# A change to a kernel

A Trainium2 kernel in raw Bass. Each change is traced through the code before it is run; then its result is given, and at the end why.

## The inputs

From the reference program:

~~~python
D_MODEL = 1024
BATCH = 1
SEQ = 256
DEPTH = 1
MEM_LEN = 256
N_BRANCH = 3
MIX_W = D_MODEL // 2
CONV_K = 3
SB_HEADS = 8
SB_HEAD_DIM = MIX_W // SB_HEADS
SB_BLOCK = 128
RET_HEADS = 4
RET_HEAD_DIM = MIX_W // RET_HEADS
RET_CHUNK = 128
XA_HEADS = 4
XA_HEAD_DIM = D_MODEL // XA_HEADS
D_FF = 4 * D_MODEL
ROPE_BASE = 10000.0
EPS = 1e-6
SPLIT_POINTS = tuple(MIX_W * i for i in range(1, 11))
IN_COLS = 10 * MIX_W + N_BRANCH * D_MODEL
DEPTH_2 = 2
N_A_LAYERS = DEPTH_2 // 2
N_B_LAYERS = DEPTH_2 - N_A_LAYERS
DN_ALPHA = (2 * DEPTH_2) ** 0.25
DN_BETA = (8 * DEPTH_2) ** -0.25
SSD_EXPAND = 2
SSD_D_INNER = SSD_EXPAND * D_MODEL
SSD_HEAD_DIM = 64
SSD_N_HEADS = SSD_D_INNER // SSD_HEAD_DIM
SSD_N_GROUPS = 8
SSD_HEADS_PER_GROUP = SSD_N_HEADS // SSD_N_GROUPS
SSD_D_STATE = 128
SSD_CONV = 4
SSD_CHUNK = 128
SSD_GN = SSD_N_GROUPS * SSD_D_STATE
SSD_CONV_DIM = SSD_D_INNER + 2 * SSD_GN
SSD_IN_DIM = 2 * SSD_D_INNER + 2 * SSD_GN + SSD_N_HEADS
SSD_DT_MIN = 0.001
def setup_inputs(seed=0):
    out = dict(first_inputs(seed))
    for name, value in second_inputs(seed + 1).items():
        if name != "x":
            out[name + "_2"] = value
    return out
def setup_inputs(seed=0):
    import zlib
    import numpy as np
    out = dict(_drawn_inputs(seed))
    spreads = {}
    factors = {'b_gate': 8.0,
     'conv_b': 5.17,
     'ret_norm_g': 8.0,
     'norm_xa_g': 8.0,
     'norm_mem_g': 8.0,
     'norm_mlp_g': 3.18,
     'ssd_conv_b_2': 5.761,
     'ssd_D_2': 3.034,
     'ssd_norm_g_2': 7.69,
     'kv_norm_g_2': 8.0,
     'q_norm_g_2': 8.0,
     'ffn_conv_b_2': 6.644}
    for name, (base, spread) in spreads.items():
        noise = np.random.default_rng([zlib.crc32(name.encode()), seed]).standard_normal(out[name].shape)
        drawn = base * np.exp(spread * noise) if base else spread * noise
        out[name] = __import__('jax').numpy.asarray(drawn.astype(out[name].dtype))
    for name, factor in factors.items():
        out[name] = (out[name] * factor).astype(out[name].dtype)
    return out
~~~

## The kernel

This version passes the check below. Parts that the changes do not touch are left out, as marked.

~~~python
import math
from contextlib import ExitStack
import concourse.bass as bass
import numpy as np
from concourse import mybir
F32 = mybir.dt.float32
F32R = mybir.dt.float32r
I32 = mybir.dt.int32
ALU = mybir.AluOpType
ACT = mybir.ActivationFunctionType
AX_X = mybir.AxisListType.X
P = 128
T = 256
NT = T // P
D = 1024
KD = D // P
MIX = D // 2
# ... lines 18 to 34 left out
MLP_GROUPS = D_FF // 256
FFN_GROUPS = FFN // 256
# ... lines 37 to 60 left out
    last = groups - 1
# ... lines 62 to 64 left out
C_IDENT, C_TRI, C_BIG, C_MASK, C_INVF, C_END = 0, 128, 256, 384, 768, 800
# ... lines 66 to 92 left out
class Plan:
    def __init__(self):
        self.units, self.at = [], {}
        self.drains, self.fills = [0] * 8, [0] * 8
        self.use = {}
        self.turn, self.summed = 0, 0
    def unit(self, key, w, k0, kt, c0, n):
        assert key not in self.at, key
        self.at[key] = len(self.units)
        self.units.append((w.rearrange("(k p) n -> p k n", p=P)[:, k0:k0 + kt, c0:c0 + n], kt, n))
    def gemm(self, key, unit, bank=None):
        if bank is None:
            bank, self.turn = self.turn, (self.turn + 1) % 4
        assert key not in self.use, key
        self.use[key] = (bank, self.drains[bank], ("unit", self.at[unit]))
        self.drains[bank] += 1
    def small(self, key, bank):
        assert key not in self.use, key
        self.use[key] = (bank, self.drains[bank], ("fill", self.fills[bank]))
        self.drains[bank] += 1
        self.fills[bank] += 1
    def early(self, key):
        bank, self.turn = self.turn, (self.turn + 1) % 4
        self.small(key, bank)
    def named(self, key, bank, signal, value):
        assert key not in self.use, key
        self.use[key] = (bank, self.drains[bank], (signal, value))
        self.drains[bank] += 1
    def sums(self, name, last, banks):
        wide = last[0] == last[1]
        early = 0
        for t in range(NT):
            for c in range(2):
                key = name + (c, t) if isinstance(name, tuple) else (name, c, t)
                if (c, t) == (1, 1) or not wide and c == 0 or not wide and t == 1:
                    self.gemm(key, last[c], banks[2 * c + t])
                else:
                    early += 1
                    self.named(key, banks[2 * c + t], "bank_summed", self.summed + early)
        self.summed += early
    def sums_by_tile(self, name, units, banks):
        wide = len(units) == 1
        for t in range(NT):
            for c in range(2):
                key = name + (c, t) if isinstance(name, tuple) else (name, c, t)
                if (c, t) == (1, 1) or t == 1 and not wide:
                    self.gemm(key, units[0 if wide else c], banks[2 * c + t])
# ... lines 140 to 145 stand in the diff
                self.small((name, t, c), banks[2 * c + t])
    def transposes(self, name, count, banks):
        for j in range(count):
            self.small((name, j), banks[j])
def plan(w):
    p = Plan()
    w_in = w["w_in"][0]
    p.small("g_mix", 3)
    p.transposes("h1", 4, (4, 5, 6, 7))
    SQ, SK, SV, RET, CB, CC, CH, GATE = (MIX * j for j in (3, 4, 5, 6, 0, 1, 2, 10))
    for name, col in (("sq", SQ), ("sk", SK)):
        for j in range(2):
            p.unit((name, j), w_in, 0, KD, col + 256 * j, 256)
            p.gemm((name, j), (name, j))
# ... lines 160 to 181 left out
    for name, col, j in (("cc", CC, 0), ("ch", CH, 0), ("cc", CC, 1), ("ch", CH, 1), ("cb", CB, 0), ("cb", CB, 1)):
        sb_slot(slot)
        p.unit((name, j), w_in, 0, KD, col + 256 * j, 256)
        p.gemm((name, j), (name, j))
        slot += 1
    step = 0
    for n in range(3):
        for hf in range(2):
            for g in range(3):
                if step == 1:
                    p.transposes("rT", 4, (4, 5, 6, 7))
                if 0 <= step - 2 < RET_HEADS:
                    p.small(("rs", step - 2), 4 + step % 2)
                if step == 3:
                    p.small(("ro", 0), 6)
# ... lines 197 to 210 stand in the diff
            for c in range(2):
                p.unit((name, k, c), weights, 4 * k, 4, 512 * c, 512)
        p.sums(name, [(name, kchunks - 1, c) for c in range(2)], banks)
    quad("wo", w["w_o"][0], 2, (0, 1, 2, 3))
    p.turn = 0
    for j in range(4):
        p.unit(("xk", j), w["w_xkv"][0], 0, KD, 256 * j, 256)
        p.gemm(("xk", j), ("xk", j))
    for c in range(2):
        if c == 1:
            p.transposes("h2", 4, (4, 5, 6, 7))
        for k in range(2):
            p.unit(("xv", c, k), w["w_xkv"][0], 4 * k, 4, D + 512 * c, 512)
# ... lines 224 to 380 left out
def build(nc, w, out):
    plan_ = plan(w)
    use, at, units = plan_.use, plan_.at, plan_.units
    ctx = ExitStack()
    with ctx:
        def sb(name, shape, dt=F32):
            return ctx.enter_context(nc.sbuf_tensor(name, shape, dt))
        def sem(name):
            return ctx.enter_context(nc.semaphore(name))
# ... lines 390 to 394 left out
        h_hi, h_lo = h_both[:, 0], h_both[:, 1]
        r_hi, r_lo = sb("r_hi", [P, KD, T], F32R), sb("r_lo", [P, KD, T], F32R)
        cst = sb("cst", [P, C_END])
        pv = sb("pv", [P, 5 * P])
        row_dt, row_alog, row_d = sb("row_dt", [P, SSD_HEADS]), sb("row_alog", [P, SSD_HEADS]), sb("row_d", [P, SSD_HEADS])
        row_kv, row_q = sb("row_kv", [P, KV_RANK]), sb("row_q", [P, Q_RANK])
        rows = sb("rows", [P, 2, D])
# ... lines 402 to 418 left out
        def room(off, *shape):
            n = int(np.prod(shape))
            assert off + n <= ARENA, (off, n)
            v = arena[:, off:off + n]
            if len(shape) == 2:
                v = v.rearrange("p (a b) -> p a b", a=shape[0])
            return v
        ident, tri, mask3, invf = cst[:, C_IDENT:C_TRI], cst[:, C_TRI:C_BIG], cst[:, C_MASK:C_INVF], cst[:, C_INVF:C_END]
# ... lines 427 to 429 left out
        row_ret = room(2688, MIX)
        sqT, svN = room(3200, 4, T), room(5248, NT, MIX)
        skT = [room(4224, 4, T), room(9344, 4, T)]
        rN = [room(6272 + 1024 * r, NT, MIX) for r in range(4)]
        uT = room(10368, 4, T + 2)
        ccT = [room(11400 + 512 * b, 2, T) for b in range(2)]
        S0 = 12424
        sb_t = [room(S0 + TRI * b, TRI) for b in range(2)]
        sb_p = [room(S0 + TRI * (2 + b), TRI) for b in range(2)]
        sb_l = room(S0 + TRI * 4, TRI)
        sb_a = [room(S0 + TRI * (5 + b), TRI) for b in range(2)]
        rqT, rkT, ropet = room(S0, 4, T), room(S0 + 1024, 4, T), room(S0 + 2048, 2, MIX)
# ... lines 442 to 450 stand in the diff
        xs = room(8320, NT, D)
        zeros = room(0, P)
        hN = room(10368, NT, D)
        kT, vN, qT = room(0, KD, T), room(2048, NT, D), room(4096, KD, T)
        xp = [room(6144 + 512 * b, NT, T) for b in range(2)]
        xpT = [room(7168 + 512 * b, 2, T) for b in range(2)]
# ... lines 457 to 463 left out
        yN = [room(12288 + 1024 * b, NT, MIX) for b in range(2)]
# ... lines 465 to 476 left out
        landed = [sem(f"landed{i}") for i in range(SLOTS)]
        hi_split, lo_split = sem("hi_split"), sem("lo_split")
        hi_begun = sem("hi_begun")
        unit_used = sem("unit_used")
        bank_summed = sem("bank_summed")
        filled = [sem(f"filled{i}") for i in range(8)]
        drained = [sem(f"drained{i}") for i in range(8)]
        x_in = [sem(f"x_in{t}") for t in range(NT)]
        ident_in = sem("ident_in")
        cst_in, cst_a_in, pv_in = sem("cst_in"), sem("cst_a_in"), sem("pv_in")
        mem_in, small_in, pos_in = sem("mem_in"), sem("small_in"), sem("pos_in")
        row_in = [sem(f"row_in{s}") for s in range(2)]
        act_step, dve_step = sem("act_step"), sem("dve_step")
        pool_step = sem("pool_step")
        x_hi = sem("x_hi")
        conv_lo, merged_lo, up_lo, f_lo, f_tap = (sem(n) for n in ("conv_lo", "merged_lo", "up_lo", "f_lo", "f_tap"))
        g_mix_in, squared = sem("g_mix_in"), sem("squared")
        x_scaled = [sem(f"x_scaled{t}") for t in range(NT)]
        first_in, first_hi, zeroed = sem("first_in"), sem("first_hi"), sem("zeroed")
        ms_ready, rstd_ready = sem("ms_ready"), sem("rstd_ready")
        normed = sem("normed")
        row_landed = [sem(f"row_landed{i}") for i in range(SSD_RING)]
# ... lines 499 to 504 stand in the diff
        residual_in = sem("residual_in")
        dt_sum, dt_log, dta_ready, cum_row = sem("dt_sum"), sem("dt_log"), sem("dta_ready"), sem("cum_row")
        s_conv, s_silu, xdt_ready, s_w, ssd_y, y_done = (sem(n) for n in ("s_conv", "s_silu", "xdt_ready", "s_w", "ssd_y", "y_done"))
        z_tanh, sk_zeroed = sem("z_tanh"), sem("sk_zeroed")
        lat_ready, q_roped, m_max, m_exp, m_p, m_o = (sem(n) for n in ("lat_ready", "q_roped", "m_max", "m_exp", "m_p", "m_o"))
        sin_arg, sin_done, stored = (sem(n) for n in ("sin_arg", "sin_done", "stored"))
# ... lines 511 to 513 left out
        def wait_bank(eng, key):
            b, _, (kind, n) = use[key]
            if kind == "unit":
                eng.wait_ge(unit_used, n + 1)
            elif kind == "fill":
                eng.wait_ge(filled[b], n + 1)
            else:
                eng.wait_ge({"sb_av": sb_av, "ssd_y": ssd_y, "m_o": m_o, "bank_summed": bank_summed}[kind], n)
            return bank[b]
        def wait_drained(eng, key):
            b, n, _ = use[key]
            eng.wait_ge(drained[b], n + 1)
# ... lines 526 to 530 left out
        def pair(b, n=2):
            return b[:, 0:n * T].rearrange("p (a t) -> p a t", a=n)
# ... lines 533 to 539 left out
        def _(sp):
            x_tiles = w["x"][0].rearrange("(t p) n -> p t n", p=P)
            sp.dma_start(xn[:, 0, :], x_tiles[:, 0, :]).then_inc(x_in[0], 16)
            def decay_row(h):
# ... lines 544 to 550 left out
                sp.dma_start(dec[h % SSD_RING], decay_rows[h, :].partition_broadcast(P)).then_inc(row_landed[h % SSD_RING], 16)
# ... lines 552 to 555 left out
            for u, (src, kt, n) in enumerate(units):
# ... lines 557 to 565 left out
                if u >= SLOTS:
                    sp.wait_ge(unit_used, u - SLOTS + 1)
# ... lines 568 to 580 left out
        def _(pool):
            def row(slot, vector):
                pool.dma_start(rows[:, slot, :], vector.partition_broadcast(P)).then_inc(row_in[slot], 16)
# ... lines 584 to 601 left out
            blocks = [(0, 0, w["ssd_conv_w_2"].rearrange("a j (c p) -> (a j c) p", p=P)),
                      (3, 8, w["ffn_conv_b_2"].rearrange("a (c p) -> (a c) p", p=P)),
                      (4, 0, w["b_gate"].rearrange("a n (c p) -> (a n c) p", p=P)),
# ... lines 605 to 611 left out
            pool.dma_start(cst[:, C_TRI:], w["constants"][:, C_TRI:]).then_inc(cst_in, 16)
            for blk, r0, src in blocks:
                pool.dma_start(pvraw[r0:r0 + src.shape[0], blk, :], src).then_inc(pv_in, 16)
            pos = w["positions_2"][0].rearrange("(t p o) -> p t o", p=P, o=1)
            for t in range(NT):
                pool.dma_start(pos_i[:, t:t + 1], pos[:, t, :]).then_inc(pos_in, 16)
# ... lines 618 to 634 stand in the diff
            after_norm(2)
            row(0, w["ln_mix_g_2"][0])
            rsqrt_tiles()
            after_norm(3)
            pool.wait_ge(cum_row, 1)
            pool.dma_start(decay_rows[:, :], crow[:, :]).then_inc(rows_stored, 16)
# ... lines 641 to 668 left out
        def _(act):
# ... lines 670 to 674 left out
            def chain(ins):
                mark(ins)
                act.wait_ge(act_step, steps[0])
            def split(u):
                _, kt, n = units[u]
                act.wait_ge(landed[u % SLOTS], landings[u])
                A(whi[u % SLOTS][:, 0:kt * n], raw[u % SLOTS][:, 0:kt * n], ACT.Copy).then_inc(hi_split, 1)
            def hi():
                if nxt[0] < n_units:
                    split(nxt[0])
                nxt[0] += 1
            def hi_half(i):
                _, kt, n = units[nxt[0]]
# ... lines 688 to 691 left out
            def part(dst, src):
                A(dst, src, ACT.Copy).then_inc(x_hi, 1)
                parts[0] += 1
            def part_bank(dst, key, n=2):
                part(dst, pair(wait_bank(act, key), n))
            def copy_bank(dst, key, src):
                b = wait_bank(act, key)
                A(dst, src(b), ACT.Copy).then_inc(drained[use[key][0]], 1)
# ... lines 700 to 702 left out
            def scaled_part_bank(dst, key, col):
                b = wait_bank(act, key)
                for ct in range(2):
                    A(dst[:, ct, :], b[:, T * ct:T * ct + T], ACT.Copy, scale=pv[:, col + ct:col + ct + 1]).then_inc(x_hi, 1)
                    parts[0] += 1
            act.dma_start(xn[:, 1, :], w["x"][0].rearrange("(t p) n -> p t n", p=P)[:, 1, :]).then_inc(x_in[1], 16)
            act.dma_start(ident, w["constants"][:, C_IDENT:C_TRI]).then_inc(ident_in, 16)
# ... lines 710 to 725 left out
            for name in ("sq", "sk"):
                for j in range(2):
# ... lines 728 to 730 left out
                    else:
                        b = wait_bank(act, (name, j))
                        A(skT[0][0:64, 2 * j:2 * j + 2, :], pair(b)[0:64], ACT.Copy)
                        A(skT[1][64:P, 2 * j:2 * j + 2, :], pair(b)[64:P], ACT.Copy).then_inc(drained[use[(name, j)][0]], 1)
# ... lines 735 to 745 left out
            for k in range(14):
                if k:
                    hi()
                if k < SB_HEADS:
# ... lines 750 to 753 left out
                    A(t_, t_, ACT.Ln, bias=1.0).then_inc(sb_ln, 1)
# ... lines 755 to 766 left out
                if k in (8, 10):
                    copy_bank(ccT[(k - 8) // 2], ("cc", (k - 8) // 2), pair)
                if k == 12:
                    wait_drained(act, ("cb", 0))
                    part(r_hi[:, 0:2, :], ccT[0])
            wait_drained(act, ("cb", 1))
            part(r_hi[:, 2:4, :], ccT[1])
            nc.scalar.preload_act_table_set("sigmoid_and_others")
            step = 0
            for n in range(3):
                for hf in range(2):
                    for g in range(3):
                        if step == 1:
                            for j in range(4):
# ... lines 781 to 811 stand in the diff
            for c in range(2):
                hi()
                if c == 1:
                    xT_parts("h2", r_hi)
                hi()
                for t in range(NT):
                    copy_bank(vN[:, t, 512 * c:512 * c + 512], ("xv", c, t), lambda b: b[:, :])
            nc.scalar.preload_act_table_set("exp_and_others")
            for k in range(XA_HEADS + 3):
                if k < XA_HEADS:
                    hi()
                    copy_bank(qT[:, 2 * k:2 * k + 2, :], ("xq", k), pair)
                if k == XA_HEADS:
                    part_bank(h_hi[:, 2 * (k - 3):2 * (k - 3) + 2, :], ("xo", k - 3))
                if 1 <= k <= XA_HEADS:
# ... lines 827 to 832 left out
                    e.then_inc(drained[use[("xs", i)][0]], 1)
# ... lines 834 to 847 left out
            def mlp_group(g):
                if g == MLP_GROUPS - 1:
                    b = wait_bank(act, ("up", g))
                    A(up_r[g % 3], pair(b), ACT.Relu).then_inc(drained[use[("up", g)][0]], 1)
# ... lines 852 to 885 left out
            A(dtv[:, :, :], dtv[:, :, :], ACT.Ln, bias=1.0).then_inc(dt_log, 1)
# ... lines 887 to 896 left out
            for m in range(16):
# ... lines 898 to 906 left out
                for ct in range(2):
                    A(scv[m % 2][:, ct, :], b[:, T * ct:T * ct + T], ACT.Identity, scale=pv[:, 96 + tile + ct:97 + tile + ct],
                      bias=pv[:, 520 + tile + ct:521 + tile + ct])
                A(spad[m % 2][:, :, 3:3 + T], pair(b), ACT.Copy).then_inc(drained[use[key][0]], 1)
# ... lines 911 to 921 left out
            def decay(h):
# ... lines 923 to 925 left out
                A(d[:, T:TRI], d[:, T:TRI], ACT.Exp, bias=negcum[:, 1, 0, h:h + 1]).then_inc(s_exp, 1)
            for u in range(SSD_UNITS):
                for n, (what, h) in enumerate(SSD_STEPS[SSD_PER_UNIT * u:SSD_PER_UNIT * (u + 1)]):
                    if n == 1:
                        if u in (2, 4, 6, 8):
                            for t in range(NT):
                                key, c = ("zz", u // 2 - 1, t), MIX * (u // 2 - 1)
                                b = wait_bank(act, key)
                                A(szN[:, t, c:c + MIX], b[:, :], ACT.Tanh, scale=0.5).then_inc(z_tanh, 1)
# ... lines 935 to 1084 left out
        def _(dve):
# ... lines 1086 to 1091 left out
            def chain(ins):
                mark(ins)
                dve.wait_ge(dve_step, steps[0])
            def split(u):
                _, kt, n = units[u]
# ... lines 1097 to 1100 left out
            def lo():
                if nxt[0] < n_units:
                    split(nxt[0])
                nxt[0] += 1
            def lo_piece(i):
                _, kt, n = units[nxt[0]]
                dve.wait_ge(hi_split, nxt[0] + 1)
                s, c = nxt[0] % SLOTS, slice(kt * n // 2 * i, kt * n // 2 * (i + 1))
                ins = V.tensor_tensor(wlo[s][:, c], raw[s][:, c], whi[s][:, c].bitcast(F32), ALU.subtract)
# ... lines 1110 to 1112 left out
            def lo_half(i):
                if nxt[0] < n_units:
                    _, kt, n = units[nxt[0]]
# ... lines 1116 to 1120 left out
                    ins = V.tensor_tensor(wlo[s][:, c], raw[s][:, c], whi[s][:, c].bitcast(F32), ALU.subtract)
# ... lines 1122 to 1124 left out
            def part(dst_lo, src, dst_hi):
                parts[0] += 1
                dve.wait_ge(x_hi, parts[0])
                return V.tensor_tensor(dst_lo, src, dst_hi.bitcast(F32), ALU.subtract)
            def part_bank(lo_, hi_, key, tiles):
                b = wait_bank(dve, key)
                part(lo_[:, tiles, :], pair(b), hi_[:, tiles, :]).then_inc(drained[use[key][0]], 1)
# ... lines 1132 to 1137 left out
            def scaled_part_bank(lo_, hi_, key, tile, col):
# ... lines 1139 to 1141 left out
                for ct in range(2):
                    ins = V.scalar_tensor_tensor(lo_[:, tile + ct, :], b[:, T * ct:T * ct + T], pv[:, col + ct:col + ct + 1],
# ... lines 1144 to 1148 left out
            def done(key):
                return drained[use[key][0]]
# ... lines 1151 to 1213 left out
            def layer_norm(name, uses, lo_name=None, rms=False, piece=None):
# ... lines 1215 to 1220 left out
                def finish(t, after=None):
# ... lines 1222 to 1225 left out
                    def weigh(c):
                        key = name(c, t)
                        x_, b = xn[:, t, halves[c]], bank[use[key][0]][:, :]
                        if rms:
                            ins = V.tensor_tensor(x_, b, rows[:, 1, halves[c]], ALU.mult)
                        else:
                            ins = V.scalar_tensor_tensor(x_, b, mv[:, t, 0:1], rows[:, 0, halves[c]], ALU.subtract, ALU.mult)
# ... lines 1233 to 1286 left out
            for i, half_rounded in enumerate((first_hi, hi_split)):
                dve.wait_ge(half_rounded, 1)
                c = slice(UNIT // 2 * i, UNIT // 2 * (i + 1))
                ins = V.tensor_tensor(wlo[0][:, c], raw[0][:, c], whi[0][:, c].bitcast(F32), ALU.subtract)
# ... lines 1291 to 1321 left out
            for k in range(14):
# ... lines 1323 to 1325 left out
                if 1 <= k <= SB_HEADS:
# ... lines 1327 to 1329 left out
                    V.scalar_tensor_tensor(a, z[:, 0:TRI], SB_DIM ** -0.5, sb_p[i % 2], ALU.mult, ALU.subtract)\
                        .then_inc(done(("z", i)), 1)
                    wait_drained(dve, ("z", i))
                    b = wait_bank(dve, ("bet", i))
                    V.tensor_tensor(a, a, b[:, 0:TRI], ALU.add).then_inc(done(("bet", i)), 1)
# ... lines 1335 to 1349 left out
                if k in (9, 11):
# ... lines 1351 to 1353 left out
                    V.tensor_tensor(uT[:, 2 * j:2 * j + 2, 2:2 + T], ccT[j], pair(b), ALU.mult).then_inc(done(("ch", j)), 1)
# ... lines 1355 to 1380 left out
                if k in (12, 13):
                    j = k - 12
                    b = wait_bank(dve, ("cb", j))
                    V.tensor_tensor(ccT[j], ccT[j], pair(b), ALU.mult).then_inc(done(("cb", j)), 1)
                    part(r_lo[:, 2 * j:2 * j + 2, :], ccT[j], r_hi[:, 2 * j:2 * j + 2, :]).then_inc(conv_lo, 1)
            step = 0
            for n in range(3):
                for hf in range(2):
                    for g in range(3):
                        lo()
                        head = step - 2
                        if 0 <= head < RET_HEADS:
                            b = wait_bank(dve, ("rs", head))
                            V.tensor_tensor(rsT[head % 2], b[:, 0:TRI], ca[:, A_D3 + TRI * head:A_D3 + TRI * (head + 1)], ALU.mult)\
                                .then_inc(done(("rs", head)), 1)
# ... lines 1396 to 1404 left out
                        if step == 7:
                            wait_inverse(ret_inverse)
                            for t in range(NT):
# ... lines 1408 to 1411 left out
                                ins.then_inc(done(("ro", t)), 1)
                        if step == 8:
# ... lines 1414 to 1417 left out
                                wait_drained(dve, ("ro", t))
                                mark(V.tensor_tensor(onN[:, t, :], onN[:, t, :], row_ret, ALU.mult))
                        if step == 9:
                            dve.wait_ge(dve_step, steps[0])
                            for t in range(NT):
                                V.tensor_tensor(onN[:, t, :], onN[:, t, :], rgs[:, t, :], ALU.mult).then_inc(ret_out, 1)
# ... lines 1424 to 1449 stand in the diff
                                norm_tile(t, memN, RMS_EPS, True)
# ... lines 1451 to 1459 stand in the diff
            rms_out(hN, xn, 0, 2)
            for _ in range(4):
                lo()
            xT_parts("h2", r_lo, r_hi)
            for _ in range(3):
                lo()
# ... lines 1466 to 1485 left out
            def xa_sum(c, tiles):
                for t in tiles:
                    key, x_ = ("wxo", c, t), xn[:, t, halves[c]]
                    b = wait_bank(dve, key)
                    V.tensor_tensor(x_, x_, b[:, :], ALU.add).then_inc(done(key), 1)
# ... lines 1491 to 1515 left out
            def mlp_part(g):
# ... lines 1517 to 1524 left out
                V.tensor_tensor(r_lo[:, s, :], up_s[g % 3], r_hi[:, s, :].bitcast(F32), ALU.subtract).then_inc(up_lo, 1)
# ... lines 1526 to 1547 left out
            for m in range(16):
# ... lines 1549 to 1552 left out
                if m == 5:
                    b = wait_bank(dve, "cum")
                    sums = b[:, 0:2 * SSD_HEADS].rearrange("p (t h) -> p t h", t=NT)
                    V.tensor_scalar(negcum[:, :, :, :], sums.unsqueeze(2).to_broadcast([P, NT, 2, SSD_HEADS]), -1.0, None, ALU.mult)\
                        .then_inc(done("cum"), 1)
                if m == 7:
# ... lines 1559 to 1561 left out
                    V.tensor_scalar(crow[:, 2 * P:TRI], b[0:H, P:2 * P], -1.0, None, ALU.mult).then_inc(done("cumT"), 1)
# ... lines 1563 to 1566 left out
                for tap in (2, 1, 0):
                    for ct in range(2):
                        y = scv[m % 2][:, ct, :]
                        ins = V.scalar_tensor_tensor(y, spad[m % 2][:, ct, tap:tap + T], pv[:, 32 * tap + tile + ct:32 * tap + tile + ct + 1],
# ... lines 1571 to 1581 left out
            def prepare(q):
                hs, cols = slice(8 * q, 8 * q + 8), slice(MIX * q, MIX * q + MIX)
# ... lines 1584 to 1599 left out
            def gate(q):
# ... lines 1601 to 1670 left out
            def ffn_taps(layer, g, x):
# ... lines 1672 to 1676 left out
                for tap in (1, 0):
                    for ct in range(2):
# ... lines 1679 to 1681 left out
                        ins = V.scalar_tensor_tensor(y, fpad[g % 2][x][:, ct, tap:tap + T], pv[:, wcol:wcol + 1], y, ALU.mult, ALU.add)
# ... lines 1683 to 1817 left out
        def _(pe):
# ... lines 1819 to 1822 left out
            def claim(key):
                b, n, _ = use[key]
                if n:
                    pe.wait_ge(drained[b], n)
                return bank[b]
            def fill(key):
                return filled[use[key][0]]
# ... lines 1830 to 1833 left out
            def weights(u):
                _, kt, n = units[u]
                pe.wait_ge(lo_split, u + 1)
                return view(whi[u % SLOTS], kt, n), view(wlo[u % SLOTS], kt, n), kt, n
            def b_unit(u, x_hi_, x_lo_, outs, tile0=0, ready=None, between=None, filled_by=None):
                w_hi, w_lo, kt, n = weights(u)
                for c in range(n // P):
                    if c % 2 == 0:
                        b = outs(c // 2)
                    if between is not None:
                        between(c)
                    o = b[:, T * (c % 2):T * (c % 2) + T]
                    for k in range(kt):
                        if ready is not None and c == 0:
                            ready(tile0 + k)
                        cs = slice(P * c, P * c + P)
                        last = three(o, w_hi[:, k, cs], w_lo[:, k, cs], x_hi_[:, tile0 + k, :], x_lo_[:, tile0 + k, :], k == 0, k == kt - 1)
                    if filled_by is not None and c % 2 and c < n // P - 1:
                        last.then_inc(filled_by(c // 2), 1)
                last.then_inc(unit_used, 1)
# ... lines 1854 to 1859 left out
            def both_unit(u, keys, between=None):
                w_hi, w_lo, kt, _ = weights(u)
# ... lines 1862 to 1869 left out
            def a_unit(u, x_hi_, x_lo_, tile0, banks, first, final, summed=False, ready=None, between=None, resumed=False):
                w_hi, w_lo, kt, n = weights(u)
                for t in range(NT):
                    for k in range(kt):
                        if ready is not None and t == 0:
                            ready(tile0 + k)
                        if between is not None and k % 2 == 0:
                            between((kt * t + k) // 2)
                        ts = slice(P * t, P * t + P)
                        last = three(banks[t][:, 0:n], x_hi_[:, tile0 + k, ts], x_lo_[:, tile0 + k, ts], w_hi[:, k, :], w_lo[:, k, :],
                                     first and k == 0, final and k == kt - 1, resumed)
                    if summed and t == 0:
                        last.then_inc(bank_summed, 1)
                last.then_inc(unit_used, 1)
            def wide_unit(u, x_hi_, x_lo_, tile0, banks, first, final, summed=False, since=None):
                w_hi, w_lo, kt, _ = weights(u)
# ... lines 1886 to 1907 left out
            def last_two_wide(us, ready, x_hi_, x_lo_, tiles, banks, before, resumed):
                for t in range(NT):
                    for c in range(2):
                        for i in range(2):
                            if (t, c) == (0, 0):
                                ready(i)
                            w_hi, w_lo, kt, _ = weights(us[i])
# ... lines 1915 to 1940 left out
            def transpose_x(name, src):
                for t in range(NT):
                    for j in range(4):
                        if j % 2 == 0:
                            halves_normed[0] += 1
                            pe.wait_ge(normed, halves_normed[0])
                        b = claim((name, j)) if t == 0 else bank[use[(name, j)][0]]
                        for ct in range(2):
                            k = 2 * j + ct
                            last = nc.tensor.transpose(b[:, T * ct + P * t:T * ct + P * t + P], src[:, t, P * k:P * k + P], ident)
                        if t == 1:
                            last.then_inc(fill((name, j)), 1)
# ... lines 1953 to 1955 left out
            def xT_ready(name):
                def ready(tile):
                    if tile % 2 == 0:
                        wait_drained(pe, (name, tile // 2))
                return ready
            def one(key):
                return lambda j: claim(key)
            def first_unit():
                h1 = [claim(("h1", j)) for j in range(4)]
                for t in range(NT):
                    for k in range(KD):
# ... lines 1967 to 1969 left out
                        if t == 1 and k % 2:
                            last.then_inc(fill(("h1", k // 2)), 1)
# ... lines 1972 to 1978 left out
                w_hi, w_lo, _, _ = weights(at[("sq", 0)])
# ... lines 1980 to 1987 left out
                last.then_inc(unit_used, 1)
            def second_unit():
# ... lines 1990 to 1996 left out
                _, w_lo, _, _ = weights(at[("sq", 1)])
# ... lines 1998 to 2000 left out
                last.then_inc(unit_used, 1)
# ... lines 2002 to 2007 left out
            nc.tensor.transpose(b[:, 0:KD], g_rows, ident[0:KD, 0:KD]).then_inc(fill("g_mix"), 1)
            first_unit()
            second_unit()
            for name in ("sq", "sk"):
                for j in range(2):
                    if name == "sk":
                        b_unit(at[(name, j)], h_hi, h_lo, one((name, j)))
                    if (name, j) == ("sk", 1):
# ... lines 2016 to 2019 left out
                        last.then_inc(fill("pv0"), 1)
                        b = claim("pv1")
                        nc.tensor.transpose(b[:, 0:96], pvraw[0:96, 3, :], ident[0:96, 0:96])
                        nc.tensor.transpose(b[:, 96:192], pvraw[0:96, 4, :], ident[0:96, 0:96]).then_inc(fill("pv1"), 1)
            banks = [claim(("sv", t)) for t in range(NT)]
# ... lines 2025 to 2027 left out
            for k in range(14):
# ... lines 2029 to 2033 left out
                if k < SB_HEADS:
# ... lines 2035 to 2037 left out
                    M(b[:, T:TRI], keys[:, hd, P:T], sqT[:, hd, P:T], start=True, stop=True).then_inc(fill(("z", k)), 1)
                if 1 <= k <= SB_HEADS:
# ... lines 2040 to 2042 left out
                    M(b[:, P:T], neg1, sb_l[:, T:TRI], start=False, stop=True).then_inc(fill(("bet", k - 1)), 1)
                if 2 <= k <= SB_HEADS + 1:
# ... lines 2045 to 2051 left out
                    cs = slice(SB_DIM * i, SB_DIM * i + SB_DIM)
                    M(o, svN[:, 0, cs], sb_a[i % 2][:, 0:T], start=True, stop=False)
                    M(o[:, P:T], svN[:, 1, cs], sb_a[i % 2][:, T:TRI], start=False, stop=True).then_inc(sb_av, 1)
                if k < 8:
                    if k % 2 == 0:
                        banks = [claim(("r", k // 2, t)) for t in range(NT)]
                    a_unit(at[("r", k // 2, k % 2)], h_hi, h_lo, 4 * (k % 2), banks, k % 2 == 0, k % 2 == 1)
# ... lines 2059 to 2064 stand in the diff
                    for g in range(3):
                        if step == 1:
                            pe.wait_ge(q_rot, 4)
                            for j in range(4):
                                b = claim(("rT", j))
                                for hh in range(2):
                                    for t in range(NT):
                                        c = P * (2 * (j % 2) + hh)
                                        last = nc.tensor.transpose(b[:, T * hh + P * t:T * hh + P * t + P], rN[j // 2][:, t, c:c + P], ident)
                                last.then_inc(fill(("rT", j)), 1)
                        head = step - 2
# ... lines 2076 to 2078 left out
                        if 0 <= head < RET_HEADS:
                            b = claim(("rs", head))
                            M(b[:, 0:T], rkT[:, head, 0:P], rqT[:, head, :], start=True, stop=True)
                            M(b[:, T:TRI], rkT[:, head, P:T], rqT[:, head, P:T], start=True, stop=True).then_inc(fill(("rs", head)), 1)
                        if 1 <= head <= RET_HEADS:
# ... lines 2084 to 2089 left out
                            s, cs = rsT[i % 2], slice(P * i, P * i + P)
# ... lines 2091 to 2093 left out
                            if i == RET_HEADS - 1:
                                o0.then_inc(fill(("ro", 0)), 1)
                                o1.then_inc(fill(("ro", 1)), 1)
                        if step == 11:
                            pe.wait_ge(ret_out, 2)
                            for j in range(2):
                                b = claim(("retT", j))
                                for ct in range(2):
                                    for t in range(NT):
# ... lines 2103 to 2110 stand in the diff
                            elif n == 1:
                                for j in range(2):
                                    wait_drained(pe, ("sbo", j))
# ... lines 2114 to 2132 stand in the diff
            for c in range(2):
                if c == 1:
                    transpose_x("h2", hN)
                banks = [claim(("xv", c, t)) for t in range(NT)]
                for k in range(2):
                    a_unit(at[("xv", c, k)], h_hi, h_lo, 4 * k, banks, k == 0, k == 1)
            def cross(k):
                if k < XA_HEADS:
                    b_unit(at[("xq", k)], r_hi, r_lo, one(("xq", k)), ready=None if k else xT_ready("h2"))
                if 1 <= k <= XA_HEADS:
# ... lines 2143 to 2149 left out
                    last.then_inc(fill(("xs", i)), 1)
                if 2 <= k <= XA_HEADS + 1:
# ... lines 2152 to 2157 left out
                    last.then_inc(fill(("xp", i)), 1)
                if k >= 3:
# ... lines 2160 to 2170 left out
                    last.then_inc(fill(("xo", i)), 1)
# ... lines 2172 to 2180 left out
            def raw_transpose(c, t):
# ... lines 2182 to 2184 left out
                for j in (2 * c, 2 * c + 1):
# ... lines 2186 to 2188 left out
                    if t == 1:
                        last.then_inc(fill(("h3", j)), 1)
# ... lines 2191 to 2200 left out
            def mlp_first():
# ... lines 2202 to 2212 left out
                last.then_inc(unit_used, 1)
# ... lines 2214 to 2230 left out
            pair = (MLP_GROUPS - 2, MLP_GROUPS - 1)
            last_two_wide([at[("down", g)] for g in pair], lambda i: pe.wait_ge(up_lo, pair[i] + 1), r_hi, r_lo,
                          [2 * (g % 3) for g in pair], mlp_banks, first_tile("h4"), False)
            def lead(name, us, first_key, back_keys):
                def half(t, c, inside=None):
# ... lines 2236 to 2245 left out
                    if t == 1:
                        last.then_inc(unit_used, 1)
                    elif c == 1:
                        last.then_inc(fill(first_key(t)), 1)
# ... lines 2250 to 2379 left out
            for u in range(SSD_UNITS):
                c, k = u // 2, u % 2
                if c < 4:
                    if k == 0:
                        banks = [claim(("zz", c, t)) for t in range(NT)]
# ... lines 2385 to 2401 left out
            def ffn(layer, name, before_last):
                banks = []
# ... lines 2404 to 2419 left out
                pair = (FFN_GROUPS - 2, FFN_GROUPS - 1)
# ... lines 2421 to 2589 left out
~~~

## The check

Each version is built for the chip and then run in the instruction-level simulator with its race detector on. The run must end, and the outputs must be finite and agree with the reference within bounds. A version can fail by a data race, a semaphore race, a deadlock, NaN or inf, wrong values, a read of memory that it has not written, or a refusal by the build. The simulator fills memory that was never written with NaN and refuses most reads of bytes that still belong to an earlier tile.

## Change 1, to the kernel above

~~~diff
--- before.py
+++ after.py
@@ -140,6 +140,10 @@
                 else:
                     self.summed += 1
                     self.named(key, banks[2 * c + t], "bank_summed", self.summed)
+    def pair_by_tile(self, name, unit, banks):
+        self.summed += 1
+        self.named(name + ("t", 0), banks[0], "bank_summed", self.summed)
+        self.gemm(name + ("t", 1), unit, banks[1])
     def tile_transposes(self, name, banks):
         for t in range(NT):
             for c in range(2):
@@ -197,14 +201,19 @@
                     p.small(("ro", 1), 7)
                 if step == 11:
                     p.transposes("retT", 2, (4, 5))
+                if step == 16:
+                    for j in range(2):
+                        p.small(("mT", j), 4 + j)
                 if g < 2:
-                    p.unit(("gate", n, hf, g), w_in, 0, KD, GATE + D * n + 512 * hf + 256 * g, 256)
-                    p.gemm(("gate", n, hf, g), ("gate", n, hf, g))
+                    p.unit(("gate", n, hf, g), w_in, 4 * g, 4, GATE + D * n + 512 * hf, 512)
+                    if g == 1:
+                        p.pair_by_tile(("gate", n, hf), ("gate", n, hf, 1), (0, 1))
                 else:
                     p.unit(("branch", n, hf), w["w_branch"][0, n], 0, 4, 512 * hf, 512)
-                    p.early(("branch", n, hf, 0))
-                    p.gemm(("branch", n, hf, 1), ("branch", n, hf))
+                    p.pair_by_tile(("branch", n, hf), ("branch", n, hf), (2, 3))
                 step += 1
+    for j in range(2):
+        p.small(("mT", 2 + j), 6 + j)
     p.transposes("memT", 4, (4, 5, 6, 7))
     def quad(name, weights, kchunks, banks):
         for k in range(kchunks):
@@ -442,9 +451,9 @@
         rsT = [room(6272 + TRI * b, TRI) for b in range(2)]
         rgs = room(7296, NT, MIX)
         onN = rN[2]
-        merged = room(3200, KD, T)
-        sig = [room(5248, 2, T), room(5760, 2, T)]
-        scaled = ccT
+        merged = room(3200, NT, D)
+        sig = [room(5248, MIX), room(5760, MIX)]
+        scaled = [room(11400 + 512 * b, MIX) for b in range(2)]
         pvraw = room(S0, 5, P)
         memN = room(8320, NT, D)
         squares, g_rows = room(6272, D), room(7552, P)[0:KD, :]
@@ -499,6 +508,7 @@
         rows_stored, row_masked, s_exp = sem("rows_stored"), sem("row_masked"), sem("s_exp")
         sb_ln, sb_l_ready, sb_exp, sb_a_ready, sb_av = (sem(n) for n in ("sb_ln", "sb_l_ready", "sb_exp", "sb_a_ready", "sb_av"))
         q_rot, rg_sig, ret_out, merged_done = (sem(n) for n in ("q_rot", "rg_sig", "ret_out", "merged_done"))
+        bias_in, gate_open = sem("bias_in"), sem("gate_open")
         xa_max, xa_p, up_sq = sem("xa_max"), sem("xa_p"), sem("up_sq")
         f_conv, f_silu, f_prod, f_last = (sem(n) for n in ("f_conv", "f_silu", "f_prod", "f_last"))
         low_out = sem("low_out")
@@ -618,17 +628,30 @@
             pool.wait_ge(unit_used, 3)
             pool.dma_start(ca, w["constants_mixers"]).then_inc(cst_a_in, 16)
             pool.wait_ge(unit_used, 8)
-            row(1, w["norm_mem_g"][0])
-            row(0, w["norm_xa_g"][0])
+            def gate_bias(n):
+                pool.dma_start(rows[:, n % 2, :], w["b_gate"][0, n].partition_broadcast(P)).then_inc(bias_in, 16)
+            gate_bias(0)
+            pool.wait_ge(bias_in, 16)
+            gate_bias(1)
             for dst, src in ((row_dt, w["ssd_dt_bias_2"][0]), (row_alog, w["ssd_A_log_2"][0]), (row_d, w["ssd_D_2"][0]),
                              (row_kv, w["kv_norm_g_2"]), (row_q, w["q_norm_g_2"][0])):
                 pool.dma_start(dst[:, :], src.partition_broadcast(P)).then_inc(small_in, 16)
             pool.dma_start(row_ret, w["ret_norm_g"][0].partition_broadcast(P)).then_inc(small_in, 16)
+            for t in range(NT):
+                wait_drained(pool, ("gate", 0, 1, "t", t))
+            pool.wait_ge(bias_in, 32)
+            gate_bias(2)
             rsqrt(8)
             for b in range(2):
                 wait_drained(pool, ("retT", b))
+            for t in range(NT):
+                wait_drained(pool, ("gate", 1, 1, "t", t))
+            row(1, w["norm_mem_g"][0])
             pool.dma_start(memN, w["mem"][0].rearrange("(t p) n -> p t n", p=P)).then_inc(mem_in, 16)
             rsqrt_tiles()
+            for t in range(NT):
+                wait_drained(pool, ("gate", 2, 1, "t", t))
+            row(0, w["norm_xa_g"][0])
             after_norm(1)
             row(1, w["final_g"])
             rsqrt_tiles()
@@ -781,31 +804,26 @@
                                 dst = (rqT, rkT)[j // 2]
                                 copy_bank(dst[:, 2 * (j % 2):2 * (j % 2) + 2, :], ("rT", j), pair)
                         hi()
-                        if g < 2:
-                            last = 2 * n + hf - 1
-                            if last >= 0:
-                                wait_drained(act, ("branch", last // 2, last % 2, g))
-                            b = wait_bank(act, ("gate", n, hf, g))
-                            col = 480 + 8 * n + 4 * hf + 2 * g
-                            A(sig[g][:, 0, :], b[:, 0:T], ACT.Sigmoid, bias=pv[:, col:col + 1])
-                            A(sig[g][:, 1, :], b[:, T:2 * T], ACT.Sigmoid, bias=pv[:, col + 1:col + 2])\
-                                .then_inc(drained[use[("gate", n, hf, g)][0]], 1)
+                        if g == 2:
+                            for t in range(NT):
+                                wait_drained(act, ("gate", n, hf, "t", t))
+                                A(sig[t], sig[t], ACT.Sigmoid).then_inc(gate_open, 1)
                         if step == 2:
                             A(rgs, rN[3], ACT.Sigmoid).then_inc(rg_sig, 1)
                         if step == 11:
                             for j in range(2):
                                 part_bank(r_hi[:, 2 * j:2 * j + 2, :], ("retT", j))
-                        if n == 2 and g == 2:
+                        if step == 16:
                             for j in range(2):
-                                act.wait_ge(merged_done, 2 * hf + j + 1)
-                                tile = 4 * (1 - hf) + 2 * j
-                                if hf == 1:
-                                    act.wait_ge(unit_used, at[("branch", 2, 1)] + 1)
-                                part(r_hi[:, tile:tile + 2, :], merged[:, 4 * hf + 2 * j:4 * hf + 2 * j + 2, :])
+                                part_bank(r_hi[:, 4 + 2 * j:6 + 2 * j, :], ("mT", j))
                         step += 1
+            hi()
+            hi()
+            for j in range(2):
+                part_bank(r_hi[:, 2 * j:2 * j + 2, :], ("mT", 2 + j))
+            hi()
             xT_parts("memT", h_hi)
-            for _ in range(4):
-                hi()
+            hi()
             for j in range(4):
                 hi()
                 copy_bank(kT[:, 2 * j:2 * j + 2, :], ("xk", j), pair)
@@ -1424,26 +1442,30 @@
                         if step == 11:
                             for j in range(2):
                                 part_bank(r_lo, r_hi, ("retT", j), slice(2 * j, 2 * j + 2))
+                        if step == 16:
+                            for j in range(2):
+                                part_bank(r_lo, r_hi, ("mT", j), slice(4 + 2 * j, 6 + 2 * j))
                         if g == 2:
-                            for j in range(2):
-                                key = ("branch", n, hf, j)
+                            cols = slice(512 * hf, 512 * hf + 512)
+                            for t in range(NT):
+                                key = ("gate", n, hf, "t", t)
                                 b = wait_bank(dve, key)
-                                for gg in range(2):
-                                    wait_drained(dve, ("gate", n, hf, gg))
-                                m = merged[:, 4 * hf + 2 * j:4 * hf + 2 * j + 2, :]
+                                if t == 0:
+                                    dve.wait_ge(bias_in, 16 * (n + 1))
+                                V.tensor_tensor(sig[t], b[:, :], rows[:, n % 2, cols], ALU.add).then_inc(done(key), 1)
+                            for t in range(NT):
+                                key = ("branch", n, hf, "t", t)
+                                b = wait_bank(dve, key)
+                                dve.wait_ge(gate_open, 2 * (2 * n + hf) + t + 1)
+                                m = merged[:, t, cols]
                                 if n == 2 and hf == 1:
-                                    dve.wait_ge(merged_done, j + 1)
-                                V.tensor_tensor(m if n == 0 else scaled[j], pair(b), sig[j], ALU.mult).then_inc(done(key), 1)
+                                    dve.wait_ge(merged_done, t + 1)
+                                V.tensor_tensor(m if n == 0 else scaled[t], b[:, :], sig[t], ALU.mult).then_inc(done(key), 1)
                                 wait_drained(dve, key)
                                 if n == 1:
-                                    chain(V.tensor_tensor(m, m, scaled[j], ALU.add))
+                                    chain(V.tensor_tensor(m, m, scaled[t], ALU.add))
                                 if n == 2:
-                                    V.tensor_tensor(m, m, scaled[j], ALU.add).then_inc(merged_done, 1)
-                        if n == 2 and g == 2:
-                            for j in range(2):
-                                tile = 4 * (1 - hf) + 2 * j
-                                part(r_lo[:, tile:tile + 2, :], merged[:, 4 * hf + 2 * j:4 * hf + 2 * j + 2, :],
-                                     r_hi[:, tile:tile + 2, :]).then_inc(merged_lo, 1)
+                                    V.tensor_tensor(m, m, scaled[t], ALU.add).then_inc(merged_done, 1)
                         if step == 13:
                             dve.wait_ge(mem_in, 16)
                             for t in range(NT):
@@ -1451,9 +1473,13 @@
                         if step == 15:
                             rms_out(memN, memN, 1, 1)
                         step += 1
+            lo()
+            lo()
+            for j in range(2):
+                part_bank(r_lo, r_hi, ("mT", 2 + j), slice(2 * j, 2 * j + 2))
+            lo()
             xT_parts("memT", h_lo, h_hi)
-            for _ in range(4):
-                lo()
+            lo()
             residual(lambda c, t: ("wo", c, t), RMS_EPS, True)
             lo()
             lo()
@@ -2059,6 +2085,15 @@
                 else:
                     key = (("cc", 0), ("ch", 0), ("cc", 1), ("ch", 1), ("cb", 0), ("cb", 1))[k - 8]
                     b_unit(at[key], h_hi, h_lo, one(key))
+            def merged_transpose(hf):
+                pe.wait_ge(merged_done, 2 * hf + 2)
+                for j in range(2):
+                    b = claim(("mT", 2 * hf + j))
+                    for ct in range(2):
+                        for t in range(NT):
+                            c = 512 * hf + P * (2 * j + ct)
+                            last = nc.tensor.transpose(b[:, T * ct + P * t:T * ct + P * t + P], merged[:, t, c:c + P], ident)
+                    last.then_inc(fill(("mT", 2 * hf + j)), 1)
             step = 0
             for n in range(3):
                 for hf in range(2):
@@ -2103,8 +2138,12 @@
                                         c = P * (2 * j + ct)
                                         last = nc.tensor.transpose(b[:, T * ct + P * t:T * ct + P * t + P], onN[:, t, c:c + P], ident)
                                 last.then_inc(fill(("retT", j)), 1)
+                        if step == 16:
+                            merged_transpose(0)
                         if g < 2:
-                            b_unit(at[("gate", n, hf, g)], h_hi, h_lo, one(("gate", n, hf, g)))
+                            if g == 0:
+                                gates = [claim(("gate", n, hf, "t", t)) for t in range(NT)]
+                            a_unit(at[("gate", n, hf, g)], h_hi, h_lo, 4 * g, gates, g == 0, g == 1, g == 1)
                         else:
                             if n == 0:
                                 pe.wait_ge(conv_lo, 2)
@@ -2114,19 +2153,20 @@
                             else:
                                 for j in range(2):
                                     wait_drained(pe, ("retT", j))
-                            b_unit(at[("branch", n, hf)], r_hi, r_lo, lambda j: claim(("branch", n, hf, j)), 4 if n == 1 else 0,
-                                   filled_by=lambda j: fill(("branch", n, hf, j)))
+                            banks = [claim(("branch", n, hf, "t", t)) for t in range(NT)]
+                            a_unit(at[("branch", n, hf)], r_hi, r_lo, 4 if n == 1 else 0, banks, True, True, True)
                         step += 1
-            transpose_x("memT", memN)
-            def quad(name, kchunks, x_hi_, x_lo_, tile_of, ready):
-                banks = []
-                for k in range(kchunks):
-                    ready(k)
-                    for c in range(2):
-                        if k == 0:
-                            banks.append([claim((name, c, t)) for t in range(NT)])
-                        a_unit(at[(name, k, c)], x_hi_, x_lo_, tile_of(k), banks[c], k == 0, k == kchunks - 1, (k, c) == (kchunks - 1, 1))
-            quad("wo", 2, r_hi, r_lo, lambda k: 4 * (1 - k), lambda k: pe.wait_ge(merged_lo, 2 * k + 2))
+            wo = [[claim(("wo", 0, t)) for t in range(NT)]]
+            for k in range(2):
+                for j in range(2):
+                    wait_drained(pe, ("mT", 2 * k + j))
+                for c in range(2):
+                    if (k, c) == (0, 1):
+                        merged_transpose(1)
+                        wo.append([claim(("wo", c, t)) for t in range(NT)])
+                    if (k, c) == (1, 0):
+                        transpose_x("memT", memN)
+                    a_unit(at[("wo", k, c)], r_hi, r_lo, 4 * (1 - k), wo[c], k == 0, k == 1, (k, c) == (1, 1))
             wait_xT("memT")
             for j in range(4):
                 b_unit(at[("xk", j)], h_hi, h_lo, one(("xk", j)))
~~~

### Trace

1. The hunks in order.
   - `Plan.pair_by_tile`: tile 0 is signalled by `bank_summed`, tile 1 by `unit_used`.
   - Plan loop: each gate unit becomes 4 k-tiles by 512 columns. Gates take banks 0 and 1, branches 2 and 3. `mT` 0,1 take banks 4,5 at step 16, and `mT` 2,3 take banks 6,7 after the loop.
   - Arena: `merged` becomes token-major [NT, D], `sig` and `scaled` become [P, 512].
   - New semaphores `bias_in` and `gate_open`.
   - Pool: `b_gate` rows go through `rows[:, n % 2]`. The `norm_mem_g` and `norm_xa_g` rows load later.
   - ACT: in-place sigmoids at `g == 2`, `mT` parts at step 16 and after the loop, four `hi()` calls respaced.
   - DVE: `mT` parts at step 16, bias adds into `sig`, products by tile, `merged` parts removed, `mT` 2,3 parts after the loop, four `lo()` calls respaced.
   - PE: `merged_transpose`, gates and branches by `a_unit`, and `wo` interleaved with the `mT` and `memT` transposes.

2. Plan shapes and signals. A gate unit was 8 × 256 = 2048 elements per partition and is now 4 × 512 = 2048, so the slot size is unchanged. Rows 0..511 for g=0 and 512..1023 for g=1 match `h_hi` tiles `4 * g`. PE calls `a_unit(..., gates, g == 0, g == 1, g == 1)`: accumulation starts at g=0, ends at g=1, and `bank_summed` rises after tile 0 of g=1. Each (n, hf) adds one for the gate, then one for the branch, in the order in which the plan counts them. For `wo`, `sums` names only (c=1, t=0) as `bank_summed`, and PE passes `summed` only at (1, 1). These counts agree.

3. Banks. A [P, 512] fp32 output is 2048 bytes, one bank. Gates are claimed at g=0 and planned at g=1. The intervening printed planned uses touch banks 4..7 only, so drain order holds. `mT` 2,3 precede `memT` on banks 6,7 both in the plan and on PE.

4. Arena. `merged` covers 3200..5248, `sig` 5248..6272 and `scaled` 11400..12424, the same ranges as before. `svN` occupied 5248..6272, and the first DVE write of `sig` now waits for `bank_summed` from a gate. The Trainium skill's TensorE page says matmuls complete in program order, so the `svN` reads are finished by then.

5. Bias rows. Could `gate_bias(2)` overwrite slot 0 while n=0 still reads it? Pool waits for `("gate", 0, 1, "t", t)` drained for both t, and those increments sit on the adds that read the row. `bias_in` is waited at 16 before load 1 and at 32 before load 2, so no two of these loads share an unfinished count. DVE waits for 16, 32 and 48. The norm rows wait on gates (1,1) for slot 1 and (2,1) for slot 0. This closes.

6. `sig` handshake, first trip (n=0, hf=0, step 2). DVE adds into `sig[0]` and `sig[1]`, incrementing `drained[0]` and `drained[1]`. ACT waits for each, applies the sigmoid, and raises `gate_open` to 1, then 2. DVE waits for `2 * (2 * n + hf) + t + 1`, which is 1, then 2. The product is followed by `wait_drained(dve, key)`, so the next add into `sig` comes after its last reader.

7. `merged` and `scaled`. For n=1 the add is chained. For n=2, hf=0 the adds raise `merged_done` to 1 and 2, and hf=1 waits `merged_done, t + 1` before rewriting `scaled[t]`. PE waits for 2, then 4. Columns 0..511 go to `r_hi` tiles 4..7 and 512..1023 to tiles 0..3, which `4 * (1 - k)` reads for `wo`. Values and ordering agree.

8. The new sigmoid block makes ACT wait on DVE at every `g == 2`. Does DVE, in any such step, first wait on something ACT issues later in the same step? The step number is 6n + 3hf + g, so `g == 2` falls at steps 2, 5, 8, 11, 14 and 17. Same-step ACT work printed after the sigmoid block is `if step == 2` (the `rgs` sigmoid), `if step == 11` (the `retT` parts) and `if step == 16` (where g is 1).

9. Step 2: `rgs` is delayed until DVE has drained the gate. The printed DVE use of `rgs` is at step 9, so no circle is visible. Any wait in lines 1396 to 1404 is not printed.

10. Step 11 (n=1, hf=1, g=2), ACT queue order. First `hi()`. Then `wait_drained(act, ("gate", n, hf, "t", t))` with t=0, for key `("gate", 1, 1, "t", 0)` on bank 0. Only afterwards comes `part_bank(r_hi[:, 2 * j:2 * j + 2, :], ("retT", j))`, whose `part` does `.then_inc(x_hi, 1)`.

11. Step 11, DVE queue order. First `lo()`. Then `if step == 11`: `part_bank(r_lo, r_hi, ("retT", j), ...)`, which calls `part`: `parts[0] += 1; dve.wait_ge(x_hi, parts[0])`. The `if g == 2` block follows, and there `V.tensor_tensor(sig[t], b[:, :], rows[:, n % 2, cols], ALU.add).then_inc(done(key), 1)` is the increment ACT needs.

12. Can either count be met from elsewhere? `drained[0]` must reach the plan's n + 1 for gate (1,1) tile 0. In this stretch bank 0 belongs to gates alone, and its next drain is that same DVE add. `x_hi` must reach the count for `retT` 0, which the ACT copy of `retT` 0 supplies; no spare ACT part is printed. The old code had no such circle: at `g < 2` ACT waited on a bank filled by PE or on branches drained at an earlier DVE step, and at g=2 it went directly to the `retT` part.

13. Closing the circle: ACT waits for `drained[0]` from the DVE add. DVE is stopped at `x_hi` before that add. The `x_hi` increment lies behind ACT's wait. PE may finish the `retT` transposes and the gate units, but it increments neither semaphore. Each engine's sequencer follows its own stream, so neither wait can be passed over.

14. Remaining places. ACT's step 16 parts have no sigmoid wait. DVE takes its step 16 parts in the same `x_hi` order. After the loop, two `hi()` and two `lo()` precede the `mT` 2,3 parts and PE runs `wo` (0,0) first; the totals stay at four each. The exact unit lead and `SLOTS` are not printed. Nothing here fails earlier than step 11.

15. Weighing: shapes, banks, bias rows, semaphore counts and the `merged` layout all check out. The one fault is the mutual wait at step 11, between ACT's new gate wait placed ahead of its `retT` parts and DVE's `retT` parts placed ahead of its gate adds. It does not depend on timing. The forecast is that the run stops there, with ACT and DVE waiting on each other and PE, Pool and the loads stalling behind them.

Verdict before the run: it deadlocks (chance of passing: 3 in 100).

### Result

The version deadlocked.

~~~text
DeadlockException: Deadlock detected!
simulate(): machine quiescent with 18 timeline(s) still parked — deadlock:
  core 0 I-126: parked on SemWait { wait: SyncWait { sync_type: semaphore, id: 108, ant_name: Some("unit_used"), wait_mode: sem_ge_imm, wait_value: Some(33), wait_reg: None }, receive_overhead_ns: 0 }
  core 0 I-2768: parked on SemWait { wait: SyncWait { sync_type: semaphore, id: 140, ant_name: Some("x_hi"), wait_mode: sem_ge_imm, wait_value: Some(13), wait_reg: None }, receive_overhead_ns: 7 }
  core 0 I-583: parked on SemWait { wait: SyncWait { sync_type: semaphore, id: 122, ant_name: Some("drained4"), wait_mode: sem_ge_imm, wait_value: Some(9), wait_reg: None }, receive_overhead_ns: 8 }
  core 0 I-6269: parked on SemWait { wait: SyncWait { sync_type: semaphore, id: 118, ant_name: Some("drained0"), wait_mode: sem_ge_imm, wait_value: Some(9), wait_reg: None }, receive_overhead_ns: 12 }
  core 0 I-944: parked on SemWait { wait: SyncWait { sync_type: semaphore, id: 118, ant_name: Some("drained0"), wait_mode: sem_ge_imm, wait_value: Some(9), wait_reg: None }, receive_overhead_ns: 8 }
[cut]
~~~

## Trying a fix

Steps 10 to 13 found this. `x_hi` >= 13 is DVE's wait in its `retT` part. Of the two waits on `drained0` >= 9, one is ACT's before `sig[0]`; the other is likely PE's claim for gate (2,0). ACT's `retT` parts must go ahead of its gate wait.

~~~diff
--- before.py
+++ after.py
@@ -805,4 +805,7 @@
                                 copy_bank(dst[:, 2 * (j % 2):2 * (j % 2) + 2, :], ("rT", j), pair)
                         hi()
+                        if step == 11:
+                            for j in range(2):
+                                part_bank(r_hi[:, 2 * j:2 * j + 2, :], ("retT", j))
                         if g == 2:
                             for t in range(NT):
@@ -811,7 +814,4 @@
                         if step == 2:
                             A(rgs, rN[3], ACT.Sigmoid).then_inc(rg_sig, 1)
-                        if step == 11:
-                            for j in range(2):
-                                part_bank(r_hi[:, 2 * j:2 * j + 2, :], ("retT", j))
                         if step == 16:
                             for j in range(2):
~~~

PE fills `retT` before its step 11 branch, needing only `ret_out` from DVE's step 9. ACT can then raise `x_hi`, DVE drains `retT` and adds the bias, and ACT's gate wait ends. The order of parts and every count stay the same. The risk is a second fault first reached after step 11: the respaced `hi()` and `lo()` calls around `wo`, the `mT` parts, or the row loads. Read by the printed lines these close, so a pass is more likely than not. Chance of passing: 77 in 100.

The patched version passed the check.

The pass confirms that the reordered queues get past step 11 and that no second fault followed; it was not run on a chip. The patch cures the fault and gives up nothing, since DVE already took `retT` before its adds. "must go ahead" is false: DVE's `retT` parts could follow its gate adds, untested. "needing only `ret_out`" is false: `claim(("retT", j))` also waits for earlier drains of banks 4 and 5.

## Why change 1 failed

The deciding rule is this: each engine follows its own stream in order, and an increment queued behind a blocked wait cannot arrive. Before the change ACT reached its `retT` parts with no wait on a same-step DVE result ahead of them. A chip would hang too (not run): the Trainium skill's architecture page gives each engine its own instruction stream, synchronised only through semaphores.

The trace in hindsight. The forecast was right, and by the right cause. Steps 10 to 13 decided it: they set the two queue orders side by side and showed that neither `drained[0]` nor `x_hi` has another source. The values 9 and 13 cannot be fully recounted, because planned uses and parts are left out. The patched version keeps the sigmoid block ahead of the `rgs` sigmoid and passed, which settles the doubt of step 9. Its pass also settles the doubt of step 14, on the unit lead, both under the simulator only. Step 4 rested on the TensorE page's completion order. The trace named no second fault, and the passing run showed none.

To carry over. When an engine's work is changed to wait on another engine's result, list both queues in order wherever they already exchange a semaphore, including special steps such as `step == 11`. Follow each wait to its increment, since the circle may also run through a third engine or a later step.
